# A change to a kernel

A Trainium2 kernel in raw Bass. Each change is traced through the code before it is run; then its result is given, and at the end why.

## The inputs

From the reference program:

~~~python
D_MODEL = 1024
BATCH = 1
SEQ = 128
DEPTH = 2
DEC_BATCH = 1
DEC_SEQ = 512
PAST_LEN = 128
GRID_W = 64
N_EVEN = (DEPTH + 1) // 2
N_ODD = DEPTH // 2
D_MIX = D_MODEL
D_A = D_MIX // 2
H_A = 4
DH_A = D_A // H_A
CHUNK = 128
D_RG = D_MIX // 2
H_RG = 8
BLK_RG = D_RG // H_RG
CONV_W = 4
RG_C = 8.0
HEAD_DIM = 64
N_HEADS = D_MIX // HEAD_DIM
N_KV = 4
GQA = N_HEADS // N_KV
WINDOW = 128
QBLK = 128
ROPE_BASE = 10000.0
D_FF = 4 * D_MODEL
N_MOD = 6
EPS = 1e-6
NEG_INF = -1e30
kernel_name = 'hybrid_dit_gmlp_rglru_swa_step'
~~~

The reference program's inputs, by name, type and shape:

~~~text
x_prompt: float32 [1, 128, 1024]
x_sample: float32 [1, 512, 1024]
c: float32 [1, 1024]
state_rglru: float32 [1, 1, 2, 512]
cache_k: float32 [1, 1, 128, 4, 64]
cache_v: float32 [1, 1, 128, 4, 64]
c_ctx: float32 [1024]
w_mod: float32 [2, 1024, 6144]
b_mod: float32 [2, 6144]
norm_mix_pre: float32 [2, 1024]
norm_mix_post: float32 [2, 1024]
norm_ffn_pre: float32 [2, 1024]
norm_ffn_post: float32 [2, 1024]
w_ffn_in: float32 [2, 1024, 4096]
w_ffn_out: float32 [2, 4096, 1024]
w_in_even: float32 [1, 1024, 2048]
w_out_even: float32 [1, 1024, 1024]
gmlp_norm: float32 [1, 512]
gmlp_ws: float32 [1, 4, 128, 128]
gmlp_bs: float32 [1, 4, 128]
rg_conv_w: float32 [1, 2, 4, 512]
rg_conv_b: float32 [1, 2, 512]
rg_wa: float32 [1, 2, 8, 64, 64]
rg_ba: float32 [1, 2, 512]
rg_wi: float32 [1, 2, 8, 64, 64]
rg_bi: float32 [1, 2, 512]
rg_lambda: float32 [1, 2, 512]
w_qkv: float32 [1, 1024, 1536]
w_out_odd: float32 [1, 1024, 1024]
attn_sink: float32 [1, 16]
~~~

## The kernel

This version passes the check below. Parts that the changes do not touch are left out, as marked.

~~~python
from contextlib import ExitStack
import numpy as np
import concourse.bass as bass
from concourse import mybir
P = 128
D = 1024
KD = D // P
TT = 5
TOK = TT * P
LAT = 4
FF = 4 * D
FC = FF // 512
HD = 64
NKV = 4
N_MOD = 6
RAWN = 2
RING = 6
AS = 6
EPS = 1e-6
G_MIX, G_FFN, CW, CB, BA, BI, LAM, ST, BS, NCOL = 0, 16, 32, 64, 72, 80, 88, 96, 104, 108
def schedule():
    loads, steps = [], []
    n = dict(block=0, a=0, b=0, m=0)
    def load(kind, **spec):
        blocks = 0 if kind == "mod" else 2
        loads.append(dict(kind=kind, first=n["block"], blocks=blocks, m=n["m"], **spec))
        n["block"] += blocks
        return len(loads) - 1
    def step(kind, uses_a=0, uses_b=0, uses_m=0, frees=0, **spec):
        s = dict(kind=kind, a=n["a"], b=n["b"], m=n["m"], split=[], **spec)
        n["a"] += uses_a
        n["b"] += uses_b
        n["m"] += uses_m
        if frees:
            done = n.setdefault("freed", 0)
            s["split"] = list(range(done + RING, done + RING + frees))
            n["freed"] = done + frees
        s["frees"] = frees
        steps.append(s)
        return s
    pend = []
    def flush():
        if pend:
            kind, layer, c, half, k = pend.pop()
            step(kind, uses_m=1, layer=layer, c=c, half=half, n=k)
    cb, nread, nvec = [0], [0], [0]
    def mod(layer, c, half):
        flush()
        ld = load("mod", layer=layer, c=c, half=half, kh=0, n=nread[0], vec=None)
        load("mod", layer=layer, c=c, half=half, kh=1, n=nread[0], vec=None)
        step("mod", uses_m=1, layer=layer, c=c, half=half, ld=ld, n=cb[0])
        pend.append(("modfin", layer, c, half, cb[0]))
        cb[0] += 1
        nread[0] += 1
    def vec_load(layer, c, half):
        v = nvec[0]
        nvec[0] += 1
        ld = load("mod", layer=layer, c=c, half=half, kh=0, n=None, vec=v)
        load("mod", layer=layer, c=c, half=half, kh=1, n=None, vec=v)
        return dict(v=v, ld=ld, half=(layer, c, half))
    def vec_sum(vec):
        flush()
        step("vsum", uses_m=1, v=vec["v"], n=cb[0])
        pend.append(("vfin", *vec["half"], cb[0]))
        cb[0] += 1
    def apair(what, tile, src, col, part=None, ld=None, norm=0, kh=0):
        if ld is None:
            ld = load("acols", src=src, col=col)
        j = loads[ld]["first"]
        if part == 0:
            return step("A", uses_a=0, what=what, tile=tile, j=j, parts=(0,), fin=False, norm=norm, kh=kh), ld
        return step("A", uses_a=2, frees=2, what=what, tile=tile, j=j, parts=(1,) if part == 1 else (0, 1), fin=True, norm=norm, kh=kh), ld
    def bgroup(what, nb, t, j, ph=None):
        step("B", uses_b=1, frees=4 if t == TT - 1 else 0, what=what, nb=nb, t=t, j=j, ph=ph)
    def bhalf(src, nb, kh):
        return loads[load("bcols", src=src, col=512 * nb, kh=kh)]["first"]
    def bload(src, nb):
        j = bhalf(src, nb, 0)
        bhalf(src, nb, 1)
        return j
    tcount = [0]
    def P_(ph, t, parts=("post", "pre")):
        for part in parts:
            if (part == "post" and ph) or (part == "pre" and ph < 4):
                step(part, ph=ph, t=t, yb=n["b"] - 1)
    def T_(ph, t, cut=True):
        step("T", uses_m=2, ph=ph, t=t, n=tcount[0])
        if cut:
            cut_()
    def cut_():
        of = next(s for s in reversed(steps) if s["kind"] == "T")
        step("cut", ph=of["ph"], t=of["t"], tm=of["m"], n=tcount[0])
        tcount[0] += 1
    def normed(ph, t):
        if t > 1:
            T_(ph, t - 2, cut=False)
        P_(ph, t, ("post",))
        if t > 1:
            cut_()
        P_(ph, t, ("pre",))
    def gate_out(layer, c, half):
        step("gout", q=gate_no(layer, c, half))
    def gate_in(layer, c, half):
        step("gin", q=gate_no(layer, c, half), layer=layer, c=c, half=half)
    def ffn(layer, fillers, late, ahead=None, vec=()):
        fill, vec = list(fillers), list(vec)
        ph = 1 if layer == 0 else 3
        def tiles(nt, part=None, ld=None):
            ld = apair("ffn", nt + 32 * layer, ("w1", layer), nt * P, part, ld, ph)[1]
            steps[-1]["by_rows"] = nt == 4 * FC - 2
            return ld
# ... lines 112 to 185 left out
    def rg(tile, d):
        step("rg", uses_a=2, tile=tile, d=d)
    def root(tile):
        step("root", tile=tile)
    fill = [(0, 2, 0), (0, 2, 1), (0, 3, 0), (0, 3, 1)]
    after = {("v", 0): [(rg, 0, 0)], ("v", 1): [(rg, 0, 1), (mod, *fill[0])], ("v", 2): [(root, 0)], ("v", 4): [(rg, 1, 0)],
             ("u", 0): [(rg, 1, 1), (step, "vroot"), (mod, *fill[1])], ("u", 1): [(root, 1)], ("u", 2): [(rg, 2, 0), (mod, *fill[2])],
             ("u", 3): [(rg, 2, 1)], ("u", 4): [(root, 2)]}
    for what, nb in (("v", 1), ("u", 0)):
# ... lines 195 to 225 left out
    for nb in (0, 1):
# ... lines 227 to 244 left out
    units = [(g, t) for t in range(TT) for g in range(NKV)]
    last = len(units) - 1
    def unit(kind, i, **uses):
        step(kind, n=i, g=units[i][0], t=units[i][1], **uses)
    def turn(i, kts):
        step("TR", n=i, g=units[i][0], t=units[i][1], kts=[kt for kt in kts if kt < len(key_tiles(units[i][1]))])
    def around(i):
        unit("S", i, heads=(0, 1))
        unit("max", i, heads=(0, 1))
        if i:
            unit("sums", i - 1)
        if i > 1 + NKV:
            turn(i - 2, (0, 1))
        if i > 2:
            unit("rest", i - 3)
        unit("S", i, heads=(2, 3))
        unit("exps", i, heads=(0, 1))
        if i < last:
            unit("Q", i + 1, uses_m=1)
        unit("max", i, heads=(2,))
        if i > 1:
            turn(i - 2, (2, 3) if i > 1 + NKV else (0,))
        unit("max", i, heads=(3,))
        if i < last:
            unit("queries", i + 1, u=n["m"] - 1)
        unit("exps", i, heads=(2, 3))
        if i > 1:
            unit("PV", i - 2, uses_m=1, alone=False)
    k_read = {}
    def keys_turned(t, group=None):
        k_read[t] = n["m"]
        step("kT", uses_m=1, t=t, group=group)
    for nb in (2, 0, 1):
        j = j_kv if nb == 2 else bload(("w_qkv",), nb)
        for t in range(TT):
# ... lines 280 to 295 left out
            if nb == 0 and t == 4:
                gate_out(1, 2, 1)
            step("rope", nb=nb, t=t, group=group, pu=k_read[t - 2] if nb == 2 and t > 2 else None)
            if nb == 1 and t == 1:
                unit("Q", 0, uses_m=1)
                unit("queries", 0, u=n["m"] - 1)
            if nb == 1 and t in (2, 3):
                around(t - 2)
        if nb == 2:
            step("kvout", group=group - t)
    for i in range(2, last + 1):
        around(i)
    def wout(nb, t, j, **spec):
        bgroup("wout", nb, t, j, ph=3)
        steps[-1].update(spec)
    j0 = bload(("w_out_odd",), 0)
    wout(0, 0, j0, pt=True)
    unit("sums", last)
    wout(0, 1, j0, pt=True)
    unit("rest", last - 2)
    for i in (last - 1, last):
        unit("PV", i, uses_m=1, alone=True)
        unit("rest", i)
    for nb in (0, 1):
        j = bload(("w_out_odd",), nb) if nb else j0
# ... lines 321 to 354 left out
def gate_no(layer, c, half):
    return 4 * layer + 2 * (c == 5) + half
def key_tiles(t):
    if t == 0:
        return [0]
    return sorted([TT] + list(range(max(1, t - 1), min(LAT, t + 1) + 1)), key=key_slot)
def key_slot(k):
    return {0: 0, 1: 1, 2: 2, TT: 3, 3: 4, 4: 5}[k]
def mask_start(t):
    return {0: P, 1: 2 * P, 4: 4 * P}.get(t, 0)
def pv_steps(n):
    return sum(len(key_tiles(t)) for t in range(TT) for _ in range(NKV) if t * NKV + _ < n)
def hybrid_step(nc, A):
    f32, f32r, bf16 = mybir.dt.float32, mybir.dt.float32r, mybir.dt.bfloat16
    ALU, ACT, AX = mybir.AluOpType, mybir.ActivationFunctionType, mybir.AxisListType
    LOADS, STEPS = schedule()
    ctx = ExitStack()
    with ctx:
        def sb(name, shape, dt=f32):
            return ctx.enter_context(nc.sbuf_tensor(name, shape, dt))
        def alias(name, shape, dt=f32):
            with nc.sbuf_tensor(name, shape, dt) as t:
                return t
        def sem(name):
            return ctx.enter_context(nc.semaphore(name))
        X = sb("X", [P, TT, D])
        EARLY_H = alias("EARLY_H", [P, 2 * KD * TOK])
        HH = sb("HH", [P, KD, TOK], f32r)
        HL = sb("HL", [P, KD, TOK], f32r)
        WHF = alias("WHF", [P, RING * 1024])
        WH = sb("WH", [P, RING, 1024], f32r)
        WL = sb("WL", [P, RING, 1024], f32r)
        RAW = sb("RAW", [P, RAWN, 2048])
        MX = alias("MX", [P, 2 * AS * TOK])
        MXR = alias("MXR", [P, 2 * AS * TOK], f32r)
        AH = sb("AH", [P, AS, TOK], f32r)
        AL = sb("AL", [P, AS, TOK], f32r)
        ACCR = alias("ACCR", [P, TT, D], f32r)
        ACC = sb("ACC", [P, TT, D])
        GG = sb("GG", [P, 4, D])
        QS = alias("QS", [P, 2, 512], f32r)
        HF = sb("HF", [P, KD, P])
        PART = sb("PART", [P, 512])
        Q2B = sb("Q2B", [P, 512])
        GC = sb("GC", [P, 8, 2, 4])
        GCB = sb("GCB", [P, 2, 2, 2, 4])
        GCN = sb("GCN", [P, 2, 2, 2, 4])
        IDN = sb("IDN", [P, P])
        CC = sb("CC", [P, 2, KD])
        CSG = sb("CSG", [P, 2, KD])
        CL = sb("CL", [P, KD, 32])
        MODC = sb("MODC", [P, 2, 4, KD, 2])
        PC = sb("PC", [P, NCOL])
        BC = sb("BC", [P, 2, N_MOD * KD])
        STAT = sb("STAT", [P, TT, 6])
        EPSC = sb("EPSC", [P, 1])
        LG = sb("LG", [P, 4, 8])
        NCL = sb("NCL", [P, 8])
        NS = sb("NS", [P, 8])
        SV = sb("SV", [P, TT, 3])
        AST = sb("AST", [P, 2, 6, 4])
        SINK = sb("SINK", [P, 16])
        NSINK = sb("NSINK", [P, 16])
        ONES = sb("ONES", [P, 32])
        PS = ctx.enter_context(nc.psum_tensor("PS", [P, 8, 512], f32))
        PSF = PS[:, :, :].rearrange("p b n -> p (b n)")
        U = ACC[:, :, 0:512]
        V = ACC[:, :, 512:1024]
        XR = MX[:, 0:2560].rearrange("p (j n) -> p j n", j=4)
        GT = MX[:, 2560:5120].rearrange("p (j n) -> p j n", j=4)
        BD = MX[:, 5120:7168].rearrange("p (w d j n) -> p w d j n", w=2, d=2, j=4)
        GMN = MX[:, 7168:7680]
        YBH, YBL = (MXR[:, c:c + 2560].rearrange("p (j n) -> p j n", j=4) for c in (0, 2560))
        YAH, YAL = ACCR[:, :, 512:1024], MXR[:, 5120:7680].rearrange("p (t n) -> p t n", t=TT)
        VSUM = [GG[:, 1 - i, :].rearrange("p (v n) -> p v n", v=2) for i in (0, 1)]
        GGF = GG[:, :, :].rearrange("p v n -> p (v n)")
        RG = [GGF[:, i * TOK:(i + 1) * TOK] for i in range(6)]
        RR, II, TH = RG[0:2], RG[2:4], RG[4:6]
        WST, WSR = HF[:, 0:4, :], HF[:, 4:8, :]
        SHEET, SHEET2 = HF[0:NCOL, 0, :], HF[0:2 * N_MOD * KD, 1, :]
        KH = AH[:, :, :].rearrange("p s n -> p (s n)")[:, 0:3072].rearrange("p (g n) -> p g n", g=NKV)
        KL = AL[:, :, :].rearrange("p s n -> p (s n)")[:, 0:3072].rearrange("p (g n) -> p g n", g=NKV)
        QK2 = GGF[:, 0:512]
        ROPE = GGF[:, 512:1024].rearrange("p (w t n) -> p w t n", w=2, t=LAT)
        KTOK = GGF[:, 1024:2048].rearrange("p (s n) -> p s n", s=4)
        Q2 = [PART[:, :], Q2B[:, :]]
        Z = GGF.rearrange("p (u h n) -> p u h n", u=2, h=4)
        XCB = sb("XCB", [P, 2 * TOK])
        XC = [XCB[:, i * TOK:(i + 1) * TOK] for i in range(2)]
        YG = XCB[:, 0:D]
        MASK = XCB[:, 0:896]
        PT_LOAD = next(i for i, ld in enumerate(LOADS) if ld.get("src") == ("w_out_odd",)) + 1
        def weights_t(i, kt):
            if i < NKV:
                return HF[:, 4 * (i % 2):4 * (i % 2) + 4, :].rearrange("p h n -> p (h n)")
            return RAW[:, (PT_LOAD - 6) % RAWN, 512 * kt:512 * kt + 512]
        def vv(t):
            c = AS * TOK * (t // 3) + 3072 + 256 * (t % 3)
            return MX[:, c:c + 256]
        def k_tok(t):
            return KTOK[:, {0: 0, TT: 1}.get(t, 2 + t % 2), :]
        HALF_H = KD * TOK // 2
        EARLY = {2: MX[:, 0:2048], 3: MX[:, 2048:4096], 4: GGF[:, 0:2048],
                 5: EARLY_H[:, HALF_H:HALF_H + 2048], 6: EARLY_H[:, 3 * HALF_H:3 * HALF_H + 2048],
                 7: GGF[:, 2048:4096]}
        RAW_NO = {ld: r for r, ld in enumerate(i for i in range(len(LOADS)) if i not in EARLY)}
        RAW_LD = sorted(RAW_NO)
# ... lines 462 to 472 left out
        b_free = [sem(f"b_free{i}") for i in range(2)]
        m_ready = [sem(f"m_ready{i}") for i in range(2)]
        m_free = [sem(f"m_free{i}") for i in range(2)]
# ... lines 476 to 496 left out
        k_out, k_hi, q_hi, q_split, sink_in = sem("k_out"), sem("k_hi"), sem("q_hi"), sem("q_split"), sem("sink_in")
        qk_ready, v_done = sem("qk_ready"), sem("v_done")
        s_done, z_ready, e_ready, p_ready, nm_ready, es_ready = (sem("s_done"), sem("z_ready"), sem("e_ready"),
                                                                 sem("p_ready"), sem("nm_ready"), sem("es_ready"))
        pt_mm = [sem(f"pt_mm{i}") for i in range(2)]
        pt_ready = [sem("pt_ready_dve"), sem("pt_ready_act")]
        PT_TILES, done = [], [0, 0]
        for t in range(TT):
            for g in range(NKV):
                nk = len(key_tiles(t))
                for kt in range(nk):
# ... lines 508 to 510 left out
        stored = sem("stored")
        def upto(eng, pair, n):
            eng.wait_ge(pair[n % 2], n // 2 + 1)
        def input_ready(eng, n):
            for half in (0, 1):
                eng.wait_ge(h_lo[half], n)
        HEAD, TAIL = slice(0, 256), slice(256, TOK)
        EARLY_OUT = [s["b"] for s in STEPS if s.get("pt")]
        CHUNK_B = [s["b"] + 1 for s in STEPS if s["kind"] == "G2" and s["t"] == TT - 1]
        PV_M = [s["m"] for s in STEPS if s["kind"] == "PV"]
        KT_M = [s["m"] for s in STEPS if s["kind"] == "kT"][-1]
        SHEET_M = [s["m"] for s in STEPS if s["kind"] == "sheet"][0]
        PART_M = [s["m"] for s in STEPS if s["kind"] in ("modfin", "vfin")]
        MOD_M = [s["m"] for s in STEPS if s["kind"] in ("mod", "vsum")]
        VSUM_M = [s["m"] for s in STEPS if s["kind"] == "vsum"]
        YA_M = [s["m"] for s in STEPS if s["kind"] == "ya"]
        Q_M = [s["m"] for s in STEPS if s["kind"] == "Q"]
        QKV_B = [s["b"] for s in STEPS if s["kind"] == "B" and s["what"] == "qkv"][-1]
        def xt_banks(t):
            return [PS[:, 2 * (t % 3) + q, :] for q in (0, 1)]
        def first_h(f):
            return ACC[:, :, P * f:P * f + P]
        def junk(ph):
            return XCB[:, 0:D] if ph == 0 else GG[:, 2 if ph % 2 else 0, :]
        OUT_LATE = LOADS[PT_LOAD + 1]["first"] % RING
        assert OUT_LATE + 2 <= RING
        ZX = WHF[:, 1024 * OUT_LATE:1024 * OUT_LATE + 2048].rearrange("p (h n) -> p h n", h=4)
        def weights_of(i):
            if i < NKV:
                return GGF[:, 2048 + 512 * i:2560 + 512 * i].rearrange("p (h n) -> p h n", h=4)
            return (Z[:, 0, :, :], ZX, Z[:, 1, :, :])[(i - NKV) % 3]
        def gate_of(tile):
            return (GT[:, 3, :], XR[:, 3, :], XC[0], XC[1])[tile]
        def step_done(eng, s):
            if s["kind"] == "A":
                upto(eng, a_ready, s["a"] + 1)
            elif s["kind"] == "B":
                upto(eng, b_ready, s["b"])
            elif s["kind"] == "G2":
                upto(eng, b_ready, s["b"] + 1)
        def conv(eng, V_, link, d, j):
            if j == 0:
                upto(eng, m_free, SHEET_M)
# ... lines 554 to 564 left out
                        ins.then_inc(xc_ready[d], 1)
                    else:
                        link(ins)
        def pt_copies(eng, copy, i, who, kts):
            for q, (unit, kt, by, _) in enumerate(PT_TILES):
                if unit == i and by == who and kt in kts:
                    upto(eng, pt_mm, q)
                    if i:
                        upto(eng, m_ready, PV_M[i - 1])
                    copy(weights_t(i, kt), PS[:, 4 + q % 2, :]).then_inc(pt_ready[who], 1)
        def w_view(ld, b):
            place = raw(ld)
            k = LOADS[ld]["kind"]
            if k == "acols":
                return place.rearrange("p (k n) -> p k n", k=KD)[:, :, P * b:P * b + P]
            return place[:, 1024 * b:1024 * b + 1024]
        def ring_view(buf, ld, j):
            k = LOADS[ld]["kind"]
            if k == "acols":
                return buf[:, j % RING, :].rearrange("p (k n) -> p k n", k=KD)
            return buf[:, j % RING, :]
        BLOCK_LOAD = {}
        for i, ld in enumerate(LOADS):
            for b in range(ld["blocks"]):
                BLOCK_LOAD[ld["first"] + b] = (i, b)
        def raw_arrived(eng, ld):
            if ld in EARLY:
                eng.wait_ge(early_in[ld], 16)
            else:
                eng.wait_ge(raw_in[RAW_NO[ld] % RAWN], 16 * (RAW_NO[ld] // RAWN + 1))
        def dram_view(ld):
            k = ld["kind"]
# ... lines 597 to 612 left out
        def raw(i):
            return EARLY[i] if i in EARLY else RAW[:, RAW_NO[i] % RAWN, :]
        def raw_dst(i, ld):
            k = {"mod": 4, "w2": 2, "acols": KD, "bcols": 4}[ld["kind"]]
            return raw(i).rearrange("p (k n) -> p k n", k=k)
        def a_bank(a):
            base = 1024 * (a % 2) + 256
            return PSF[:, base:base + TOK]
        def m_bank(u):
            return PS[:, 6 + u % 2, :]
        def modc(layer, c):
            return MODC[:, layer, {0: 0, 1: 1, 3: 2, 4: 3}[c], :, :]
        GATES = [nc.dram_tensor(f"gates{q}", (2, 512), f32).ap() for q in range(8)]
        block = ctx.enter_context(nc.Block())
        @block.sync
        def _(sp):
            for t in range(TT):
                rows = A["x_prompt"][0] if t == 0 else A["x_sample"][0, (t - 1) * P:t * P, :]
                sp.dma_start(X[:, t, :], rows).then_inc(x_in[t], 16)
            for i, ld in enumerate(LOADS):
                if i in EARLY:
                    sp.dma_start(raw_dst(i, ld), dram_view(ld)).then_inc(early_in[i], 16)
                    continue
                if RAW_NO[i] >= RAWN:
                    old = LOADS[RAW_LD[RAW_NO[i] - RAWN]]
                    if old["kind"] == "mod" and old["vec"] is not None:
                        sp.wait_ge(vec_read, 4 * old["vec"] + 2 * old["kh"] + 2)
                    elif old["kind"] == "mod" and old["kh"] == 0:
                        sp.wait_ge(mod_read, old["n"] + 1)
                    elif old["kind"] == "mod":
                        upto(sp, m_ready, old["m"])
                    else:
                        sp.wait_ge(w_lo, old["first"] + 2)
                    if i == PT_LOAD + RAWN:
                        upto(sp, m_ready, PV_M[-1])
                sp.dma_start(raw_dst(i, ld), dram_view(ld)).then_inc(raw_in[RAW_NO[i] % RAWN], 16)
            for t in range(TT):
                sp.wait_ge(x_new, 3 * TT + t + 1)
                dst = A["y_prompt"][0] if t == 0 else A["y_sample"][0, (t - 1) * P:t * P, :]
                sp.dma_start(dst, X[:, t, :]).then_inc(stored, 16)
            sp.wait_ge(stored, 16 * (2 + TT))
            sp.wait_ge(k_out, 16)
        @block.scalar
        def _(act):
            own = [0]
            def link(ins):
                own[0] += 1
                ins.then_inc(act_done, 1)
                act.wait_ge(act_done, own[0])
# ... lines 662 to 671 left out
            def split(s, soon=False):
                for j, freed_by in s["split"]:
                    if (j in s["soon"]) != soon:
                        continue
                    ld, b = BLOCK_LOAD[j]
                    raw_arrived(act, ld)
                    if soon:
                        act.wait_ge(w_used, s["soon"][j])
                    else:
                        step_done(act, freed_by)
                    nc.scalar.copy(ring_view(WH, ld, j), w_view(ld, b)).then_inc(w_hi, 1)
            for s in STEPS:
# ... lines 684 to 834 left out
                elif k == "B":
# ... lines 836 to 849 left out
                    elif s["what"] == "qkv" and s["nb"] == 2:
                        act.wait_ge(b_ready[b % 2], b // 2 + 1)
                        nc.scalar.copy(vv(s["t"]), PS[:, 4 + b % 2, 256:512]).then_inc(v_done, 1)
                elif k == "l1in":
                    upto(act, b_ready, CHUNK_B[FC - 1])
                    act.wait_ge(x_new, 2 * TT)
                    for first, src, n_ in ((0, 4, 1), (1, 0, 3), (4, 3, 3)):
                        act.dma_start(MASK[:, P * first:P * (first + n_)], A["mask"][:, P * src:P * (src + n_)]).then_inc(l1_in[0], 16)
                    act.dma_start(ROPE, A["rope"].rearrange("p (w t n) -> p w t n", w=2, t=LAT)).then_inc(l1_in[1], 16)
                    act.dma_start(k_tok(TT), A["cache_k"][0, 0].rearrange("p g d -> p (g d)")).then_inc(l1_in[2], 16)
                    act.dma_start(vv(TT), A["cache_v"][0, 0].rearrange("p g d -> p (g d)")).then_inc(l1_in[3], 16)
# ... lines 861 to 863 left out
                elif k == "kT":
                    u, c = s["m"], P * key_slot(s["t"])
                    act.wait_ge(m_ready[u % 2], u // 2 + 1)
                    nc.scalar.copy(KH[:, :, c:c + P], m_bank(u).rearrange("p (g n) -> p g n", g=NKV)).then_inc(k_hi, 1)
                elif k == "kvout":
                    upto(act, b_free, s["group"])
# ... lines 870 to 872 left out
                elif k == "exps":
                    i, z = s["n"], s["n"] % 2
                    nk = P * len(key_tiles(s["t"]))
                    act.wait_ge(nm_ready, 2 * i + 1 + s["heads"][0] // 2)
                    for h in s["heads"]:
                        nc.scalar.activation(weights_of(i)[:, h, 0:nk], weights_of(i)[:, h, 0:nk], ACT.Exp, scale=0.125,
                                             bias=AST[:, z, 1, h:h + 1], accum_out=AST[:, z, 2, h:h + 1]).then_inc(e_ready, 1)
                    if 3 in s["heads"]:
                        act.wait_ge(sink_in, i + 1)
                        nc.scalar.activation(AST[:, z, 3, :], AST[:, z, 4, :], ACT.Exp).then_inc(es_ready, 1)
                elif k == "TR":
                    if s["n"] == NKV:
                        act.wait_ge(w_lo, LOADS[PT_LOAD]["first"] + 2)
                    pt_copies(act, nc.scalar.copy, s["n"], 1, s["kts"])
                elif k == "PV":
                    i, g, t = s["n"], s["g"], s["t"]
                    if s["alone"]:
                        pt_copies(act, nc.scalar.copy, i, 1, range(4))
                    u = s["m"]
                    act.wait_ge(m_ready[u % 2], u // 2 + 1)
                    nc.scalar.copy(HH[:, 2 * g:2 * g + 2, t * P:t * P + P], m_bank(u)[:, 0:256].rearrange("p (k n) -> p k n", k=2))\
# ... lines 894 to 896 left out
        def _(pool):
            def query_split(i):
                g, t = i % NKV, i // NKV
                if i > 1:
                    upto(pool, m_ready, Q_M[i - 2])
                q = ACC[:, t, 256 * g:256 * g + 256].rearrange("p (h d) -> p h d", h=4)
                hi, lo = (Q2[i % 2].rearrange("p (h w d) -> p h w d", h=4, w=2)[:, :, w, :] for w in (0, 1))
                nc.gpsimd.tensor_copy(hi.bitcast(f32r), q).then_inc(q_hi, 1)
                pool.wait_ge(q_hi, i + 1)
                nc.gpsimd.tensor_tensor(lo, q, hi, ALU.subtract).then_inc(q_split, 1)
            for s in STEPS:
                k = s["kind"]
                if k == "sums":
                    i, z = s["n"], s["n"] % 2
                    nk = P * len(key_tiles(s["t"]))
                    pool.wait_ge(sum_ready, i + 1)
                    inv = AST[:, z, 5, :].unsqueeze(2).broadcast_to([P, 4, nk])
                    w = weights_of(i)[:, :, 0:nk]
                    nc.gpsimd.tensor_tensor(w, w, inv, ALU.mult).then_inc(p_ready, 1)
                if k == "rope" and (s["nb"], s["t"]) == (1, 0):
                    upto(pool, b_free, s["group"])
                    query_split(0)
                if k == "Q":
                    if s["n"] + 1 == NKV:
                        pool.wait_ge(qk_ready, 3 * LAT)
                    if s["n"] < TT * NKV - 1:
                        query_split(s["n"] + 1)
                if k == "exps" and 3 in s["heads"]:
                    i, z = s["n"], s["n"] % 2
                    if i == 0:
                        pool.wait_ge(const_in[9], 16)
                    pool.wait_ge(nm_ready, 2 * i + 2)
                    nc.gpsimd.tensor_tensor(AST[:, z, 4, :], SINK[:, 4 * s["g"]:4 * s["g"] + 4], AST[:, z, 1, :], ALU.add)\
                        .then_inc(sink_in, 1)
                if s["kind"] == "cut":
                    t = s["t"]
                    pool.wait_ge(h_hi, 2 * s["n"] + 2)
                    cols = slice(t * P, t * P + P)
                    nc.gpsimd.tensor_tensor(HL[:, 4:8, cols], HF[:, 4:8, :], HH[:, 4:8, cols].bitcast(f32), ALU.subtract)\
                        .then_inc(h_lo[1], 1)
                if k == "B" and s["what"] == "u" and s["t"] == TT - 1:
                    pool.wait_ge(h_sum, 3)
                for j, _ in s["split"]:
                    ld, b = BLOCK_LOAD[j]
                    pool.wait_ge(w_hi, j + 1)
                    for piece in (0, 1):
                        cut = (lambda v: v[:, 4 * piece:4 * piece + 4, :]) if LOADS[ld]["kind"] == "acols" else \
                            (lambda v: v[:, 512 * piece:512 * piece + 512])
                        ins = nc.gpsimd.tensor_tensor(cut(ring_view(WL, ld, j)), cut(w_view(ld, b)),
                                                      cut(ring_view(WH, ld, j)).bitcast(f32), ALU.subtract)
                    ins.then_inc(w_lo, 1)
        @block.vector
        def _(dve):
            own = [0]
            V_ = nc.vector
            def link(ins):
                own[0] += 1
                ins.then_inc(dve_done, 1)
                dve.wait_ge(dve_done, own[0])
# ... lines 956 to 962 left out
            def scans(d, j):
                seg = lambda lo, hi: slice(lo, hi) if d == 0 else slice(hi - 1, lo - 1 if lo else None, -1)
                link(V_.tensor_tensor_scan(TH[d][:, seg(0, P)], RR[d][:, seg(0, P)], II[d][:, seg(0, P)], 0.0, ALU.mult, ALU.add))
                link(V_.tensor_tensor_scan(TH[d][:, seg(P, TOK)], RR[d][:, seg(P, TOK)], II[d][:, seg(P, TOK)],
                                           PC[:, ST + 4 * d + j:ST + 4 * d + j + 1], ALU.mult, ALU.add))
                end = P - 1 if d == 0 else 0
                V_.tensor_copy(NS[:, 4 * d + j:4 * d + j + 1], TH[d][:, end:end + 1]).then_inc(h_ready, 1)
            def remainder(i):
                u, g, t = PV_M[i], i % NKV, i // NKV
                dve.wait_ge(mix_hi, i + 1)
                cols = slice(t * P, t * P + P)
                V_.tensor_tensor(HL[:, 2 * g:2 * g + 2, cols], m_bank(u)[:, 0:256].rearrange("p (k n) -> p k n", k=2),
                                 HH[:, 2 * g:2 * g + 2, cols].bitcast(f32), ALU.subtract).then_inc(m_free[u % 2], 1)
# ... lines 976 to 992 left out
            def y_in_acc(s):
                if s["ph"] % 2:
                    upto(dve, b_free, s["yb"])
                    upto(dve, b_free, s["yb"] - TT)
                else:
                    upto(dve, b_free, s["yb"] - 1)
                    upto(dve, b_free, s["yb"])
            nmod = nchain = nkt = nscale = 0
            for s in STEPS:
# ... lines 1002 to 1285 left out
                elif k == "ya":
                    u, t = s["m"], s["t"]
                    upto(dve, m_ready, u)
                    V_.tensor_copy(YAH[:, t, :], m_bank(u)).then_inc(ya_hi, 1)
                    dve.wait_ge(ya_hi, t + 1)
                    V_.tensor_tensor(YAL[:, t, :], m_bank(u), YAH[:, t, :].bitcast(f32), ALU.subtract).then_inc(m_free[u % 2], 1)
                elif k == "max":
                    i, t, z = s["n"], s["t"], s["n"] % 2
# ... lines 1294 to 1299 left out
                    if i == NKV and h0 == 0:
                        dve.wait_ge(k_out, 16)
                        dve.wait_ge(qk_ready, 3 * LAT)
                    if i > NKV + 1 and h0 == 0:
                        upto(dve, pt_mm, pv_steps(i - 2) - 1)
                    for h in s["heads"]:
                        dve.wait_ge(s_done, 4 * i + h + 1)
                        V_.tensor_tensor_reduce(out=weights_of(i)[:, h, 0:nk], in0=PS[:, h, 0:nk], in1=MASK[:, m0:m0 + nk], scale=1.0,
                                                scalar=-3.0e38, op0=ALU.add, op1=ALU.max, accum_out=AST[:, z, 0, h:h + 1])\
                            .then_inc(z_ready, 1)
                    if s["heads"][-1] % 2:
                        h0 = s["heads"][-1] - 1
                        dve.wait_ge(z_ready, 4 * i + h0 + 2)
                        two, sink = slice(h0, h0 + 2), slice(4 * s["g"] + h0, 4 * s["g"] + h0 + 2)
                        V_.scalar_tensor_tensor(AST[:, z, 1, two], AST[:, z, 0, two], -0.125, NSINK[:, sink], ALU.mult, ALU.min)                            .then_inc(nm_ready, 1)
# ... lines 1315 to 1319 left out
                    dve.wait_ge(es_ready, i + 1)
                    link(V_.tensor_tensor(AST[:, z, 2, :], AST[:, z, 2, :], AST[:, z, 3, :], ALU.add))
                    V_.reciprocal(AST[:, z, 5, :], AST[:, z, 2, :]).then_inc(sum_ready, 1)
                elif k == "TR":
                    if s["n"] == NKV:
                        dve.wait_ge(w_lo, LOADS[PT_LOAD]["first"] + 2)
                    pt_copies(dve, V_.tensor_copy, s["n"], 0, s["kts"])
                elif k == "PV" and s["alone"]:
                    pt_copies(dve, V_.tensor_copy, s["n"], 0, range(4))
        @block.tensor
        def _(pe):
            MM = nc.tensor.matmul
            TR = nc.tensor.transpose
            def split3(out, w, x, first, last):
                (wh, wl), (xh, xl) = w, x
                MM(out, wh, xh, start=first, stop=False)
                MM(out, wh, xl, start=False, stop=False)
                return MM(out, wl, xh, start=False, stop=last)
            def a_acquire(a):
                if a >= 2:
                    pe.wait_ge(a_free[a % 2], a // 2)
            def b_acquire(b):
                if b >= 2:
                    pe.wait_ge(b_free[b % 2], b // 2)
            def m_acquire(u):
                if u >= 2:
                    pe.wait_ge(m_free[u % 2], u // 2)
            RANGE = ((0, 256), (256, TOK))
            def first_rows(i, j, kts):
                wh = WH[:, j % RING, :].rearrange("p (k n) -> p k n", k=KD)
                wl = WL[:, j % RING, :].rearrange("p (k n) -> p k n", k=KD)
                for kt in kts:
                    pe.wait_ge(h0_lo, kt + 1)
                    for c0, c1 in RANGE:
                        ins = split3(a_bank(i)[:, c0:c1], (wh[:, kt, :], wl[:, kt, :]), (HH[:, kt, c0:c1], HL[:, kt, c0:c1]),
                                     kt == 0, kt == KD - 1)
                return ins
            ntiles = 0
            for s in STEPS:
# ... lines 1359 to 1568 left out
                elif k == "Q":
                    u, g, t = s["m"], s["g"], s["t"]
                    m_acquire(u)
                    pe.wait_ge(q_split, s["n"] + 1)
                    for h in range(4):
                        ins = TR(m_bank(u)[:, P * h:P * h + P], Q2[s["n"] % 2][:, P * h:P * h + P], IDN[:, :])
                    ins.then_inc(m_ready[u % 2], 1)
                elif k == "S":
# ... lines 1577 to 1582 left out
                    for h in s["heads"]:
                        if i:
                            pe.wait_ge(z_ready, 4 * (i - 1) + h + 1)
                        q = QS[:, i % 2, P * h:P * h + P]
                        out, keys = PS[:, h, 0:P * nt], slice(P * slot, P * (slot + nt))
                        MM(out, q, KH[:, g, keys], start=True, stop=False)
                        ins = MM(out, q, KL[:, g, keys], start=False, stop=True)
                        ins.then_inc(s_done, 1)
                elif k in ("TR", "PV"):
                    i, g, t = s["n"], s["g"], s["t"]
                    keys = key_tiles(t)
                    base = pv_steps(i)
                    if k == "TR" or s["alone"]:
                        pe.wait_ge(p_ready, i + 1)
                    if k == "TR" and i == 0:
                        upto(pe, b_free, QKV_B - 1)
                        upto(pe, b_free, QKV_B)
                    if i == TT * NKV - 2:
                        for b in EARLY_OUT:
                            upto(pe, b_free, b)
                    def transposed(kt):
                        q = base + kt
                        if q >= 2:
                            _, _, by, count = PT_TILES[q - 2]
                            pe.wait_ge(pt_ready[by], count)
                        for h in range(4):
                            ins = TR(PS[:, 4 + q % 2, P * h:P * h + P], weights_of(i)[:, h, P * kt:P * kt + P], IDN[:, :])
                        ins.then_inc(pt_mm[q % 2], 1)
                    def values(kt, u):
                        _, _, by, count = PT_TILES[base + kt]
                        pe.wait_ge(pt_ready[by], count)
                        pt = weights_t(i, kt).rearrange("p (a s n) -> p s a n", a=2, s=2)
                        for par in (0, 1):
                            ins = MM(PS[64 * par:64 * par + 64, 6 + u % 2, 0:256], vv(keys[kt])[:, HD * g:HD * g + HD],
                                     pt[:, par, :, :], start=(kt == 0), stop=(kt == len(keys) - 1))
                        return ins
                    if k == "TR":
                        for kt in s["kts"]:
                            transposed(kt)
                        continue
                    u = s["m"]
                    m_acquire(u)
                    if i == 0:
                        pe.wait_ge(v_done, TT)
                        pe.wait_ge(l1_in[3], 16)
                    if s["alone"]:
                        transposed(0)
                    for kt in range(1, len(keys)):
                        if s["alone"]:
                            transposed(kt)
                        values(kt - 1, u)
                    values(len(keys) - 1, u).then_inc(m_ready[u % 2], 1)
_W = ["x_prompt", "x_sample", "c", "cache_k", "cache_v", "c_ctx", "w_mod", "b_mod", "norm_mix_post", "norm_ffn_post",
      "w_ffn_in", "w_ffn_out", "w_in_even", "w_out_even", "gmlp_norm", "gmlp_ws", "rg_wa", "rg_wi", "w_qkv", "w_out_odd",
      "attn_sink"]
# ... lines 1638 to 1652 left out
    rope = np.stack([cos, sin]).reshape(2, LAT, P, HD).transpose(2, 0, 1, 3).reshape(P, -1).astype(np.float32)
    return dict(ident=np.eye(P, dtype=np.float32), sel=sel, mask=mask, rope=np.ascontiguousarray(rope))
def kernel(**inputs):
# ... lines 1656 to 1665 left out
    A = {n: nc.dram_tensor(f"in_{n}", a.shape, mybir.dt.from_np(a.dtype), kind="ExternalInput").ap() for n, a in arrays.items()}
    for n, shape in outs.items():
        A[n] = nc.dram_tensor(f"out_{n}", shape, mybir.dt.float32, kind="ExternalOutput").ap()
# ... lines 1669 to 1674 left out
~~~

## The check

Each version is built for the chip and then run in the instruction-level simulator with its race detector on. The run must end, and the outputs must be finite and agree with the reference within bounds. A version can fail by a data race, a semaphore race, a deadlock, NaN or inf, wrong values, a read of memory that it has not written, or a refusal by the build. The simulator fills memory that was never written with NaN and refuses most reads of bytes that still belong to an earlier tile.

## Change 1, to the kernel above

~~~diff
--- before.py
+++ after.py
@@ -247,29 +247,34 @@
     def unit(kind, i, **uses):
         step(kind, n=i, g=units[i][0], t=units[i][1], **uses)
     def turn(i, kts):
-        step("TR", n=i, g=units[i][0], t=units[i][1], kts=[kt for kt in kts if kt < len(key_tiles(units[i][1]))])
+        step("TR", uses_m=1 if i < NKV else 0, n=i, g=units[i][0], t=units[i][1],
+             kts=[kt for kt in kts if kt < len(key_tiles(units[i][1]))])
     def around(i):
         unit("S", i, heads=(0, 1))
         unit("max", i, heads=(0, 1))
         if i:
             unit("sums", i - 1)
+        if 2 < i <= 2 + NKV:
+            unit("PV", i - 3, uses_m=1)
         if i > 1 + NKV:
             turn(i - 2, (0, 1))
-        if i > 2:
+        if i > 2 + NKV:
             unit("rest", i - 3)
         unit("S", i, heads=(2, 3))
         unit("exps", i, heads=(0, 1))
         if i < last:
             unit("Q", i + 1, uses_m=1)
         unit("max", i, heads=(2,))
+        if 2 < i <= 2 + NKV:
+            unit("rest", i - 3)
         if i > 1:
             turn(i - 2, (2, 3) if i > 1 + NKV else (0,))
-        unit("max", i, heads=(3,))
         if i < last:
             unit("queries", i + 1, u=n["m"] - 1)
+        unit("max", i, heads=(3,))
         unit("exps", i, heads=(2, 3))
-        if i > 1:
-            unit("PV", i - 2, uses_m=1, alone=False)
+        if i > 1 + NKV:
+            unit("PV", i - 2, uses_m=1)
     k_read = {}
     def keys_turned(t, group=None):
         k_read[t] = n["m"]
@@ -296,14 +301,14 @@
             if nb == 0 and t == 4:
                 gate_out(1, 2, 1)
             step("rope", nb=nb, t=t, group=group, pu=k_read[t - 2] if nb == 2 and t > 2 else None)
-            if nb == 1 and t == 1:
+            if nb == 0 and t == 4:
                 unit("Q", 0, uses_m=1)
                 unit("queries", 0, u=n["m"] - 1)
-            if nb == 1 and t in (2, 3):
-                around(t - 2)
+            if nb == 1 and t < 4:
+                around(t)
         if nb == 2:
             step("kvout", group=group - t)
-    for i in range(2, last + 1):
+    for i in range(NKV, last + 1):
         around(i)
     def wout(nb, t, j, **spec):
         bgroup("wout", nb, t, j, ph=3)
@@ -311,10 +316,12 @@
     j0 = bload(("w_out_odd",), 0)
     wout(0, 0, j0, pt=True)
     unit("sums", last)
+    turn(last - 1, range(4))
+    unit("rest", last - 2)
     wout(0, 1, j0, pt=True)
-    unit("rest", last - 2)
+    turn(last, range(4))
     for i in (last - 1, last):
-        unit("PV", i, uses_m=1, alone=True)
+        unit("PV", i, uses_m=1)
         unit("rest", i)
     for nb in (0, 1):
         j = bload(("w_out_odd",), nb) if nb else j0
@@ -363,7 +370,7 @@
 def mask_start(t):
     return {0: P, 1: 2 * P, 4: 4 * P}.get(t, 0)
 def pv_steps(n):
-    return sum(len(key_tiles(t)) for t in range(TT) for _ in range(NKV) if t * NKV + _ < n)
+    return sum(len(key_tiles(t)) for t in range(1, TT) for _ in range(NKV) if t * NKV + _ < n)
 def hybrid_step(nc, A):
     f32, f32r, bf16 = mybir.dt.float32, mybir.dt.float32r, mybir.dt.bfloat16
     ALU, ACT, AX = mybir.AluOpType, mybir.ActivationFunctionType, mybir.AxisListType
@@ -444,9 +451,14 @@
         YG = XCB[:, 0:D]
         MASK = XCB[:, 0:896]
         PT_LOAD = next(i for i, ld in enumerate(LOADS) if ld.get("src") == ("w_out_odd",)) + 1
+        LAST = TT * NKV - 1
         def weights_t(i, kt):
             if i < NKV:
-                return HF[:, 4 * (i % 2):4 * (i % 2) + 4, :].rearrange("p h n -> p (h n)")
+                return ACC[:, 0, 512 * (i % 2):512 * (i % 2) + 512]
+            if i == LAST and kt:
+                return HF[:, 4 * (kt - 1):4 * kt, :].rearrange("p h n -> p (h n)")
+            if i == LAST:
+                return RAW[:, (PT_LOAD - 6) % RAWN, 512 * 3:512 * 4]
             return RAW[:, (PT_LOAD - 6) % RAWN, 512 * kt:512 * kt + 512]
         def vv(t):
             c = AS * TOK * (t // 3) + 3072 + 256 * (t % 3)
@@ -501,7 +513,7 @@
         pt_mm = [sem(f"pt_mm{i}") for i in range(2)]
         pt_ready = [sem("pt_ready_dve"), sem("pt_ready_act")]
         PT_TILES, done = [], [0, 0]
-        for t in range(TT):
+        for t in range(1, TT):
             for g in range(NKV):
                 nk = len(key_tiles(t))
                 for kt in range(nk):
@@ -525,6 +537,8 @@
         VSUM_M = [s["m"] for s in STEPS if s["kind"] == "vsum"]
         YA_M = [s["m"] for s in STEPS if s["kind"] == "ya"]
         Q_M = [s["m"] for s in STEPS if s["kind"] == "Q"]
+        TR_M = [s["m"] for s in STEPS if s["kind"] == "TR" and s["n"] < NKV]
+        GATE_PART = [s["m"] for s in STEPS if s["kind"] == "modfin" and (s["layer"], s["c"]) == (1, 2)][-1]
         QKV_B = [s["b"] for s in STEPS if s["kind"] == "B" and s["what"] == "qkv"][-1]
         def xt_banks(t):
             return [PS[:, 2 * (t % 3) + q, :] for q in (0, 1)]
@@ -565,13 +579,20 @@
                         ins.then_inc(xc_ready[d], 1)
                     else:
                         link(ins)
+        def pt_bank(i, kt):
+            if i >= LAST - 1:
+                return PS[:, (3 * (i - LAST + 1) + kt) % 4, :]
+            return PS[:, 4 + (pv_steps(i) + kt) % 2, :]
         def pt_copies(eng, copy, i, who, kts):
             for q, (unit, kt, by, _) in enumerate(PT_TILES):
                 if unit == i and by == who and kt in kts:
                     upto(eng, pt_mm, q)
-                    if i:
+                    if i < LAST:
                         upto(eng, m_ready, PV_M[i - 1])
-                    copy(weights_t(i, kt), PS[:, 4 + q % 2, :]).then_inc(pt_ready[who], 1)
+                    else:
+                        eng.wait_ge(s_done, 4 * (LAST + 1))
+                        upto(eng, m_ready, PV_M[LAST - NKV])
+                    copy(weights_t(i, kt), pt_bank(i, kt)).then_inc(pt_ready[who], 1)
         def w_view(ld, b):
             place = raw(ld)
             k = LOADS[ld]["kind"]
@@ -880,14 +901,19 @@
                     if 3 in s["heads"]:
                         act.wait_ge(sink_in, i + 1)
                         nc.scalar.activation(AST[:, z, 3, :], AST[:, z, 4, :], ACT.Exp).then_inc(es_ready, 1)
+                elif k == "TR" and s["n"] < NKV:
+                    u, i = s["m"], s["n"]
+                    upto(act, m_ready, u)
+                    act.wait_ge(q_split, 2 * (i % 2) + 2)
+                    if i > 1:
+                        upto(act, m_ready, PV_M[i - 2])
+                    nc.scalar.copy(weights_t(i, 0), m_bank(u)).then_inc(m_free[u % 2], 1)
                 elif k == "TR":
                     if s["n"] == NKV:
                         act.wait_ge(w_lo, LOADS[PT_LOAD]["first"] + 2)
                     pt_copies(act, nc.scalar.copy, s["n"], 1, s["kts"])
                 elif k == "PV":
                     i, g, t = s["n"], s["g"], s["t"]
-                    if s["alone"]:
-                        pt_copies(act, nc.scalar.copy, i, 1, range(4))
                     u = s["m"]
                     act.wait_ge(m_ready[u % 2], u // 2 + 1)
                     nc.scalar.copy(HH[:, 2 * g:2 * g + 2, t * P:t * P + P], m_bank(u)[:, 0:256].rearrange("p (k n) -> p k n", k=2))\
@@ -913,14 +939,17 @@
                     inv = AST[:, z, 5, :].unsqueeze(2).broadcast_to([P, 4, nk])
                     w = weights_of(i)[:, :, 0:nk]
                     nc.gpsimd.tensor_tensor(w, w, inv, ALU.mult).then_inc(p_ready, 1)
+                if k == "rope" and (s["nb"], s["t"]) == (0, 3):
+                    upto(pool, b_free, s["group"] - 3)
+                    upto(pool, m_ready, GATE_PART)
+                    query_split(0)
                 if k == "rope" and (s["nb"], s["t"]) == (1, 0):
                     upto(pool, b_free, s["group"])
-                    query_split(0)
-                if k == "Q":
-                    if s["n"] + 1 == NKV:
-                        pool.wait_ge(qk_ready, 3 * LAT)
-                    if s["n"] < TT * NKV - 1:
-                        query_split(s["n"] + 1)
+                if k == "Q" and s["n"] < LAST:
+                    g, t = (s["n"] + 1) % NKV, (s["n"] + 1) // NKV
+                    if t:
+                        pool.wait_ge(qk_ready, LAT * (1 + g // 2) + t)
+                    query_split(s["n"] + 1)
                 if k == "exps" and 3 in s["heads"]:
                     i, z = s["n"], s["n"] % 2
                     if i == 0:
@@ -1300,7 +1329,10 @@
                     if i == NKV and h0 == 0:
                         dve.wait_ge(k_out, 16)
                         dve.wait_ge(qk_ready, 3 * LAT)
-                    if i > NKV + 1 and h0 == 0:
+                    if i == NKV + 2 and h0 == 0:
+                        for u in TR_M[-2:]:
+                            upto(dve, m_ready, u)
+                    elif i > NKV + 2 and h0 == 0:
                         upto(dve, pt_mm, pv_steps(i - 2) - 1)
                     for h in s["heads"]:
                         dve.wait_ge(s_done, 4 * i + h + 1)
@@ -1320,12 +1352,10 @@
                     dve.wait_ge(es_ready, i + 1)
                     link(V_.tensor_tensor(AST[:, z, 2, :], AST[:, z, 2, :], AST[:, z, 3, :], ALU.add))
                     V_.reciprocal(AST[:, z, 5, :], AST[:, z, 2, :]).then_inc(sum_ready, 1)
-                elif k == "TR":
+                elif k == "TR" and s["n"] >= NKV:
                     if s["n"] == NKV:
                         dve.wait_ge(w_lo, LOADS[PT_LOAD]["first"] + 2)
                     pt_copies(dve, V_.tensor_copy, s["n"], 0, s["kts"])
-                elif k == "PV" and s["alone"]:
-                    pt_copies(dve, V_.tensor_copy, s["n"], 0, range(4))
         @block.tensor
         def _(pe):
             MM = nc.tensor.matmul
@@ -1592,30 +1622,39 @@
                     i, g, t = s["n"], s["g"], s["t"]
                     keys = key_tiles(t)
                     base = pv_steps(i)
-                    if k == "TR" or s["alone"]:
+                    if k == "TR":
                         pe.wait_ge(p_ready, i + 1)
-                    if k == "TR" and i == 0:
+                    if k == "TR" and i == NKV:
                         upto(pe, b_free, QKV_B - 1)
                         upto(pe, b_free, QKV_B)
-                    if i == TT * NKV - 2:
-                        for b in EARLY_OUT:
-                            upto(pe, b_free, b)
                     def transposed(kt):
                         q = base + kt
-                        if q >= 2:
-                            _, _, by, count = PT_TILES[q - 2]
+                        if i == LAST - 1 or (i == LAST and kt == 0):
+                            pe.wait_ge(z_ready, 4 * (LAST + 1))
+                        elif i == LAST or q >= 2:
+                            _, _, by, count = PT_TILES[q - (4 if i == LAST else 2)]
                             pe.wait_ge(pt_ready[by], count)
                         for h in range(4):
-                            ins = TR(PS[:, 4 + q % 2, P * h:P * h + P], weights_of(i)[:, h, P * kt:P * kt + P], IDN[:, :])
+                            ins = TR(pt_bank(i, kt)[:, P * h:P * h + P], weights_of(i)[:, h, P * kt:P * kt + P], IDN[:, :])
                         ins.then_inc(pt_mm[q % 2], 1)
                     def values(kt, u):
-                        _, _, by, count = PT_TILES[base + kt]
-                        pe.wait_ge(pt_ready[by], count)
+                        if i < NKV:
+                            upto(pe, m_free, TR_M[i])
+                        else:
+                            _, _, by, count = PT_TILES[base + kt]
+                            pe.wait_ge(pt_ready[by], count)
                         pt = weights_t(i, kt).rearrange("p (a s n) -> p s a n", a=2, s=2)
                         for par in (0, 1):
                             ins = MM(PS[64 * par:64 * par + 64, 6 + u % 2, 0:256], vv(keys[kt])[:, HD * g:HD * g + HD],
                                      pt[:, par, :, :], start=(kt == 0), stop=(kt == len(keys) - 1))
                         return ins
+                    if k == "TR" and i < NKV:
+                        u = s["m"]
+                        m_acquire(u)
+                        for h in range(4):
+                            ins = TR(m_bank(u)[:, P * h:P * h + P], weights_of(i)[:, h, 0:P], IDN[:, :])
+                        ins.then_inc(m_ready[u % 2], 1)
+                        continue
                     if k == "TR":
                         for kt in s["kts"]:
                             transposed(kt)
@@ -1625,13 +1664,9 @@
                     if i == 0:
                         pe.wait_ge(v_done, TT)
                         pe.wait_ge(l1_in[3], 16)
-                    if s["alone"]:
-                        transposed(0)
-                    for kt in range(1, len(keys)):
-                        if s["alone"]:
-                            transposed(kt)
-                        values(kt - 1, u)
-                    values(len(keys) - 1, u).then_inc(m_ready[u % 2], 1)
+                    for kt in range(len(keys)):
+                        ins = values(kt, u)
+                    ins.then_inc(m_ready[u % 2], 1)
 _W = ["x_prompt", "x_sample", "c", "cache_k", "cache_v", "c_ctx", "w_mod", "b_mod", "norm_mix_post", "norm_ffn_post",
       "w_ffn_in", "w_ffn_out", "w_in_even", "w_out_even", "gmlp_norm", "gmlp_ws", "rg_wa", "rg_wi", "w_qkv", "w_out_odd",
       "attn_sink"]
~~~

### Trace

1. Hunks, in order.
   - `turn` takes `uses_m=1` for units below NKV. `around` moves PV, "rest", and "queries" against "max" of head 3.
   - Q 0 moves to nb 0, t 4, and `around(0..3)` to nb 1, t 0..3.
   - In the tail, `turn(18)` and `turn(19)` become separate steps.
   - `pv_steps` and `PT_TILES` start at t = 1.
   - `weights_t` uses ACC tile 0 for units 0..3, and HF plus RAW column 1536 for unit 19.
   - `TR_M`, `GATE_PART` and `pt_bank` (banks 0..3 for units 18 and 19) are new, and the waits in `pt_copies` change.
   - ACT copies the early TR banks. Pool splits queries earlier. DVE's wait at i = 6 changes. PE's `transposed`, `values` and TR/PV branches change.

2. `PT_TILES` counts. Tiles per unit are 3 for t = 1, 4 for t = 2 and 3, and 3 for t = 4. So `pv_steps` gives 0 for unit 4, 12 for 8, 28 for 12, 44 for 16, 50 for 18 and 53 for 19. Both definitions start at t = 1, so `PT_TILES[base + kt]` names the right entry. Unit 4 has q = 0 and 1 with no wait, and q = 2 waits for entry 0. Banks 4 and 5 were last B banks, and PE now waits `upto(pe, b_free, QKV_B - 1)` and `QKV_B` at i == NKV. That closes the first use.

3. Do the tail banks collide? Unit 18 uses banks 0, 1, 2 and unit 19 uses 3, 0, 1. Unit 18 and the first tile of 19 wait `z_ready` 80, which is DVE's last read of the S banks. Unit 19 kt 1 is q = 54 and waits for entry 50, the bank 0 copy; q = 55 waits for entry 51, bank 1. The `EARLY_OUT` wait goes away, but these units no longer touch banks 4 and 5, so nothing is left for it to guard.

4. Where do unit 19's weights land? Column 1536 of RAW is kt = 3, last read by unit 15, and the copy waits `PV_M[LAST - NKV]` = `PV_M[15]`. HF was last read for the h split, before the qkv matmuls; the copy waits `s_done` 80, which PE raises after those matmuls. For unit 18 the copy waits `PV_M[17]`. These places hold.

5. ACC tile 0. Unit 0 writes columns 0:512, the tile 0 queries of groups 0 and 1. ACT waits `q_split` 2*(0)+2 = 2, so splits 0 and 1 have finished reading. Unit 1 writes 512:1024 and waits 4. Units 2 and 3 also wait `PV_M[0]` and `PV_M[1]`. The source is m_bank(u), guarded by `m_ready`. ScalarE may read PSUM and write SBUF, so the operand is legal.

6. Pool. At rope (0,3), `s["group"] - 3` is the group of tile 0 of nb 0, and Q2[0] is PART, guarded by `GATE_PART`. Split 1 reads columns 256:512 of the same group. Split 2 runs at the Q 1 step, inside `around(0)`, after the rope (1,0) wait. For t > 0 the count `LAT * (1 + g // 2) + t` fits a `qk_ready` that rises 4 per nb in order 2, 0, 1: unit 4 wants 5 and unit 6 wants 9. The increments themselves are left out.

7. DVE at i = 6 writes Z[1], which is GGF 2048:4096, the weights of units 0..3. It waits `m_ready` of the last two TR steps, units 2 and 3. Matmuls complete in program order per the Trainium skill's TensorE page, so units 0 and 1 are covered. For i = 7 it waits q = 2, the last tile of unit 4, which shared Z[0].

8. Now the m numbering, since TR takes an m slot. In `around(2)` let n["m"] be k before Q.
   - `unit("Q", 3, uses_m=1)` records m = k, and n["m"] becomes k+1.
   - "max" of head 2 uses none.
   - `turn(0, (0,))` is TR with `uses_m=1`: it records m = k+1, and n["m"] becomes k+2.
   - `unit("queries", i + 1, u=n["m"] - 1)` records u = k+1.

   Is k+1 the bank of Q 3? No: it is the bank of TR 0. Before the change, TR used no m, so the same expression gave k. At nb 0, t 4, "queries" follows Q directly and u is right. In `around(0)` and `around(1)` there is no turn, so those are right too. For i = 2, 3, 4, 5 the number is wrong, that is for the queries of units 3, 4, 5 and 6. From i = 6, TR uses 0 and it is right again.

9. Does the "queries" handler use u? Its code is left out and the diff does not touch it. The step's own `m` would be n["m"], one past Q, so the explicit `u` argument exists to name the bank to wait for, read and free. The printed Q branch on PE does `m_acquire(u)` and raises `m_ready`; neither the printed handlers nor any added line frees the Q bank, so the "queries" consumer must.

10. Following it on the semaphores. Bank k%2 holds Q 3; its `m_free` stays at the count of earlier uses, k//2. `m_free[(k+1)%2]` is raised by ACT's TR copy, `.then_inc(m_free[u % 2], 1)`, and again by "queries" 3. On PE, `around(3)` starts with S for heads 0 and 1: QS was filled, though from the TR bank, but S first waits `upto(pe, m_free, Q_M[3])`, that is k//2 + 1 on the k parity. Next on PE comes PV 0 with u = k+2. It runs `m_acquire(k+2)`: `pe.wait_ge(m_free[k % 2], (k + 2) // 2)`, that is k//2 + 1.

11. Can another increment satisfy that? The k parity needs the release of Q 3. The extra increment is on the other parity. "queries" 4 names the TR 1 bank, which PE issues only after PV 0, so its `m_ready` never rises. "rest" 0, which frees PV 0's own bank, needs PV 0 itself. PE therefore stays at the first of these waits, and `s_done`, `m_ready` and the stores behind them never advance.

12. Is another fault met earlier? "queries" 3 reads the TR bank after its `m_ready`, so the write is ordered. If DVE runs it, ACT may read the same bank at the same time, and the PSUM page treats reads by two engines of one bank and quadrant as a collision. That depends on timing and on a hidden engine choice. The double increment on the other parity comes from two sources, but PE's wait on it for k+3 is behind the blocked wait; `values` waits on `upto(pe, m_free, TR_M[0])` only after `m_acquire` as well. Wrong scores for unit 3 never reach an output.

13. Moving S 0 forward to nb 1, t 0 also asks that every key transpose precede it on PE. Those lines are left out, and nothing printed contradicts it.

14. Ranking: the lost release of Q 3's bank follows on every schedule once "queries" uses its `u`, and it stops PE in `around(3)`. The bank overlap and the doubly raised semaphore are possible side effects, less certain to be reported first. The residual doubt is the unseen handler. The version is forecast to hang.

Verdict before the run: it deadlocks (chance of passing: 7 in 100).

### Result

The version failed with a data race.

~~~text
PsumBankConflict: PSUM bank conflict (core 0): DVE READ(PS) and the earlier Activation READ(PS) both use PSUM bank 7, partitions 0-31, and nothing orders them: the earlier instruction is Activation instruction #439 and engine DVE is only synchronized with Activation instructions through #436.
Prior Instruction I-1338 : ACT TensorCopy wait:S[q_split]>=2 out=[dt.float32@ACC_set:[[5120, 128], [1, 512]]] in=[dt.float32@PS_set+3584:[[4096, 128], [1, 512]]]  update:S[m_free1]++1
Current Instruction I-4538 : DVE TensorCopy wait:S[s_done]>=8 out=[dt.float32r@QS_set+512:[[1024, 128], [1, 512]]] in=[dt.float32@PS_set+3584:[[4096, 128], [1, 512]]]  update:S[m_free1]++1
~~~

## Trying a fix

Steps 8 and 12 found it: DVE's copy into QS_set+512 with `s_done` >= 8 is "queries" 3, reading bank 7, where ACT's `q_split` >= 2 copy drains TR 0. The repair must hand "queries" the slot recorded at its own Q; the Q 0 site is adjacent and right.

~~~diff
--- before.py
+++ after.py
@@ -265,4 +265,5 @@
         if i < last:
             unit("Q", i + 1, uses_m=1)
+            q_slot = n["m"] - 1
         unit("max", i, heads=(2,))
         if 2 < i <= 2 + NKV:
@@ -271,5 +272,5 @@
             turn(i - 2, (2, 3) if i > 1 + NKV else (0,))
         if i < last:
-            unit("queries", i + 1, u=n["m"] - 1)
+            unit("queries", i + 1, u=q_slot)
         unit("max", i, heads=(3,))
         unit("exps", i, heads=(2, 3))
~~~

"queries" 3 now reads and frees the bank of Q 3, while ACT alone drains and frees the bank of TR 0. Each slot is released once, so `m_acquire` for PV 0 and Q 4 counts correctly and the early units can advance. The risk is a second fault hidden until now: the reuse of ACC tile 0, the tail banks, or a left-out wait that suited the old order. The printed waits cover these, so a pass is likely. Chance of passing: 86 in 100.

The patched version passed the check.

The check passes, so its run meets neither the reported conflict nor a hang; the patched version was not run on a chip. The patch cures the fault and gives up nothing of the change: no wait is added and no step moves. The forecast's "The printed waits cover these" goes too far, since a left-out wait cannot be covered by printed ones. The patch also rests on the left-out "queries" handler. The message shows what that handler does: DVE copies bank 7 into `QS_set+512` and raises `m_free1`, so it reads and frees one bank, the one of the slot that `u` names.

## Why change 1 failed

Two engines that read one PSUM bank in the same 32-partition quadrant need an order between them, although neither writes. The rule is the check's, and the Trainium skill's PSUM page agrees for VectorE and ScalarE. Before the change TR took no m slot, so `n["m"] - 1` still named Q's bank when "queries" was traced.

A chip would be harmed. Overlapping reads raise `PSUM_COLLISION`, and even without overlap unit 3 gets turned weights as queries and Q 3's bank is never released (not run).

The trace in hindsight. Steps 8 and 9 hold, and so does the lost release of Q 3's bank in steps 10 and 11. The hang that they derive was not run, because the check stopped at the bank conflict first; in the patched version "queries" 3 frees Q 3's bank.

Step 12 and the ranking in step 14 went wrong. Step 12 said of the two reads, "That depends on timing and on a hidden engine choice", and step 14 called the overlap "less certain to be reported first". The check looks for a missing order, so timing does not excuse the pair. The position was in the printed steps: "queries" 3 and the TR 0 copy belong to `around(2)`, while the blocked PV 0 comes in `around(3)`. Given a DVE reader, the conflict is met before the hang. The reader's engine stood in left-out lines, so that part of the doubt was fair.

To carry over. When a step kind starts to take a slot from a shared counter, recheck every later `n[...] - 1` that names an earlier step's slot. If it now names another step's PSUM bank, look first for two engines that access that bank in one quadrant with no order between them, reads against reads included, before following the lost release to a hang.
